# FFN hand-over from the last up-projection pair to the first down pass: product order, operand loads, engine schedules and the final hidden-tile turn

A Trainium2 kernel in raw Bass, reviewed for correctness before it was run.

## The reference

~~~python
import math
import jax, jax.numpy as jnp
from jax import lax
import numpy as np
D_MODEL = 1024
BATCH = 1
SEQ = 1024
DEPTH = 2
N_A = max(1, DEPTH // 2)
N_B = DEPTH - N_A
D_CONV = D_MODEL
CONV_K = 3
N_HEADS = 16
HEAD_DIM = D_MODEL // N_HEADS
D_ATTN = N_HEADS * HEAD_DIM
Q_BLOCK = 128
EPS = 1e-6
def rmsnorm(x, g):
    xf = x.astype(jnp.float32)
    y = xf * lax.rsqrt(jnp.mean(xf * xf, axis=-1, keepdims=True) + EPS)
    return (y * g.astype(jnp.float32)).astype(x.dtype)
def modulation(c, w, b, n):
    m = jax.nn.silu(c) @ w + b
    return jnp.split(m, n, axis=-1)
def modulated_norm(x, g, shift, scale):
    return rmsnorm(x, g) * (1.0 + scale[:, None, :]) + shift[:, None, :]
def causal_dwconv(u, w):
    return lax.conv_general_dilated(
        u, w[:, None, :].astype(u.dtype), window_strides=(1,),
        padding=[(CONV_K - 1, 0)], dimension_numbers=("NWC", "WIO", "NWC"),
        feature_group_count=u.shape[-1])
def short_conv_layer(x, c, mod_w, mod_b, norm_g, w_in, conv_w, w_out):
    shift, scale, gate = modulation(c, mod_w, mod_b, 3)
    h = modulated_norm(x, norm_g, shift, scale)
    proj = h @ w_in
    b_gate, c_gate, u, z = jnp.split(proj, 4, axis=-1)
    y = b_gate * causal_dwconv(c_gate * u, conv_w)
    y = y * jax.nn.silu(z)
    return x + gate[:, None, :] * (y @ w_out)
def stick_breaking_attention(q, k, v):
    seq = q.shape[2]
    inv_sqrt_d = 1.0 / math.sqrt(q.shape[-1])
    outs = []
    for i in range(seq // Q_BLOCK):
        q0 = i * Q_BLOCK
        kend = q0 + Q_BLOCK
        qb = q[:, :, q0:kend].astype(jnp.float32)
        kb = k[:, :, :kend].astype(jnp.float32)
        vb = v[:, :, :kend]
        z = jnp.einsum('bhqd,bhkd->bhqk', qb, kb) * inv_sqrt_d
        qpos = q0 + jnp.arange(Q_BLOCK)[:, None]
        kpos = jnp.arange(kend)[None, :]
        mask = kpos < qpos
        log_beta = jax.nn.log_sigmoid(z)
        log_1m_beta = jnp.where(mask, log_beta - z, 0.0)
        suffix = lax.cumsum(log_1m_beta, axis=3, reverse=True) - log_1m_beta
        a = jnp.where(mask, jnp.exp(log_beta + suffix), 0.0)
        outs.append(jnp.einsum('bhqk,bhkd->bhqd', a.astype(vb.dtype), vb))
    return jnp.concatenate(outs, axis=2)
def split_heads(t):
    b, s, _ = t.shape
    return t.reshape(b, s, N_HEADS, HEAD_DIM).transpose(0, 2, 1, 3)
def stick_breaking_layer(x, c, k, v, mod_w, mod_b, norm_g, w_qz, w_out):
    shift, scale, gate = modulation(c, mod_w, mod_b, 3)
    h = modulated_norm(x, norm_g, shift, scale)
    proj = h @ w_qz
    q, z = jnp.split(proj, 2, axis=-1)
    o = stick_breaking_attention(split_heads(q), k, v)
    b, _, s, _ = o.shape
    o = o.transpose(0, 2, 1, 3).reshape(b, s, D_ATTN)
    o = o * jax.nn.silu(z)
    return x + gate[:, None, :] * (o @ w_out)
def first_inputs(seed: int = 0) -> dict:
    key = jax.random.key(seed)
    ks = jax.random.split(key, 20)
    D = D_MODEL
    nrm = lambda k, shape, s: jax.random.normal(k, shape, jnp.float32) * s
    return {
        "x": nrm(ks[0], (BATCH, SEQ, D), 1.0),
        "c": nrm(ks[1], (BATCH, D), 1.0),
        "a_mod_w": nrm(ks[2], (N_A, D, 3 * D), 0.02),
        "a_mod_b": nrm(ks[3], (N_A, 3 * D), 0.01),
        "a_norm_g": 1.0 + nrm(ks[4], (N_A, D), 0.02),
        "a_w_in": nrm(ks[5], (N_A, D, 4 * D_CONV), D ** -0.5),
        "a_conv_w": nrm(ks[6], (N_A, CONV_K, D_CONV), CONV_K ** -0.5),
        "a_w_out": nrm(ks[7], (N_A, D_CONV, D), D_CONV ** -0.5),
        "kv_mod_w": nrm(ks[8], (D, 2 * D), 0.02),
        "kv_mod_b": nrm(ks[9], (2 * D,), 0.01),
        "kv_norm_g": 1.0 + nrm(ks[10], (D,), 0.02),
        "w_kv": nrm(ks[11], (D, 2 * D_ATTN), D ** -0.5),
        "b_mod_w": nrm(ks[12], (N_B, D, 3 * D), 0.02),
        "b_mod_b": nrm(ks[13], (N_B, 3 * D), 0.01),
        "b_norm_g": 1.0 + nrm(ks[14], (N_B, D), 0.02),
        "b_w_qz": nrm(ks[15], (N_B, D, 2 * D_ATTN), D ** -0.5),
        "b_w_out": nrm(ks[16], (N_B, D_ATTN, D), D_ATTN ** -0.5),
        "final_norm_g": 1.0 + nrm(ks[17], (D,), 0.02),
    }
def first_block(x, c, a_mod_w, a_mod_b, a_norm_g, a_w_in, a_conv_w, a_w_out,
              kv_mod_w, kv_mod_b, kv_norm_g, w_kv,
              b_mod_w, b_mod_b, b_norm_g, b_w_qz, b_w_out, final_norm_g):
    k = v = None
    for layer in range(DEPTH):
        if layer < N_A:
            x = short_conv_layer(x, c, a_mod_w[layer], a_mod_b[layer], a_norm_g[layer],
                                 a_w_in[layer], a_conv_w[layer], a_w_out[layer])
        else:
            if layer == N_A:
                kv_shift, kv_scale = modulation(c, kv_mod_w, kv_mod_b, 2)
                hkv = modulated_norm(x, kv_norm_g, kv_shift, kv_scale)
                k_flat, v_flat = jnp.split(hkv @ w_kv, 2, axis=-1)
                k, v = split_heads(k_flat), split_heads(v_flat)
            j = layer - N_A
            x = stick_breaking_layer(x, c, k, v, b_mod_w[j], b_mod_b[j], b_norm_g[j],
                                     b_w_qz[j], b_w_out[j])
    return rmsnorm(x, final_norm_g)
DEPTH_2 = 1
CHUNK = 64
POOL_WINDOWS = (2, 4, 8, 16)
N_POOL_GROUPS = len(POOL_WINDOWS)
POOL_GROUP_DIM = D_MODEL // 8
POOL_DIM = N_POOL_GROUPS * POOL_GROUP_DIM
N_HEADS_2 = 8
HEAD_DIM_2 = D_MODEL // 16
V_HEAD_DIM = 2 * HEAD_DIM_2
QK_DIM = N_HEADS_2 * 2 * HEAD_DIM_2
V_DIM = N_HEADS_2 * V_HEAD_DIM
IN_DIM = POOL_DIM + 2 * QK_DIM + V_DIM
D_FF = 4 * D_MODEL
N_BRANCHES = 2
def rmsnorm_2(x, g):
    xf = x.astype(jnp.float32)
    y = xf * lax.rsqrt(jnp.mean(xf * xf, axis=-1, keepdims=True) + EPS)
    return (y * g.astype(jnp.float32)).astype(x.dtype)
def head_rmsnorm(x, g):
    xf = x.astype(jnp.float32)
    return xf * lax.rsqrt(jnp.mean(xf * xf, axis=-1, keepdims=True) + EPS) * g.astype(jnp.float32)
def alibi_slopes(n):
    return jnp.asarray(np.array([2.0 ** (-8.0 * (i + 1) / n) for i in range(n)], dtype=np.float32))
def pool_mixer(u, w_grp, scale):
    B, S, _ = u.shape
    uf = u.astype(jnp.float32).reshape(B, S, N_POOL_GROUPS, POOL_GROUP_DIM)
    csum = jnp.pad(jnp.cumsum(uf, axis=1), ((0, 0), (1, 0), (0, 0), (0, 0)))
    t = jnp.arange(S)
    pooled = []
    for g, w in enumerate(POOL_WINDOWS):
        lo = jnp.maximum(t + 1 - w, 0)
        win_sum = csum[:, 1:, g] - csum[:, lo, g]
        cnt = (t + 1 - lo).astype(jnp.float32)
        pooled.append(win_sum / cnt[None, :, None])
    mixed = jnp.stack(pooled, axis=2) - uf
    y = jnp.einsum('bsgc,gcd->bsgd', mixed, w_grp.astype(jnp.float32))
    return (y.reshape(B, S, POOL_DIM) * scale.astype(jnp.float32)).astype(u.dtype)
def diff_attention(q, k, v, g_q, g_k, lam, g_sub, lambda_init):
    B, S = q.shape[0], q.shape[1]
    qn = head_rmsnorm(q, g_q) * (HEAD_DIM_2 ** -0.5)
    kn = head_rmsnorm(k, g_k)
    vf = v.astype(jnp.float32)
    lam = lam.astype(jnp.float32)
    slopes = alibi_slopes(N_HEADS_2)
    pos = jnp.arange(S)
    key_chunk = pos // CHUNK
    nb = S // Q_BLOCK
    q_blocks = qn.reshape(B, nb, Q_BLOCK, N_HEADS_2, 2, HEAD_DIM_2).transpose(1, 0, 2, 3, 4, 5)
    q_pos = pos.reshape(nb, Q_BLOCK)
    neg = jnp.finfo(jnp.float32).min
    def block(args):
        qblk, qp = args
        s = jnp.einsum('bqhid,bkhid->bihqk', qblk, kn)
        dist = jnp.abs(qp[:, None] - pos[None, :]).astype(jnp.float32)
        bias = -slopes[:, None, None] * dist
        allowed = key_chunk[None, :] <= (qp // CHUNK)[:, None]
        s = jnp.where(allowed, s + bias, neg)
        p = jax.nn.softmax(s, axis=-1)
        a = p[:, 0] - lam * p[:, 1]
        return jnp.einsum('bhqk,bkhe->bqhe', a, vf)
    o = lax.map(block, (q_blocks, q_pos))
    o = o.transpose(1, 0, 2, 3, 4).reshape(B, S, N_HEADS_2, V_HEAD_DIM)
    o = head_rmsnorm(o, g_sub) * (1.0 - lambda_init)
    return o.reshape(B, S, V_DIM).astype(v.dtype)
def second_inputs(seed: int = 0) -> dict:
    key = jax.random.key(seed)
    ks = jax.random.split(key, 20)
    f32 = jnp.float32
    def nrm(k, shape, fan_in):
        return jax.random.normal(k, shape, f32) * (fan_in ** -0.5)
    def gain(k, shape):
        return 1.0 + 0.05 * jax.random.normal(k, shape, f32)
    return {
        "x": jax.random.normal(ks[0], (BATCH, SEQ, D_MODEL), f32),
        "g_mix": gain(ks[1], (DEPTH_2, D_MODEL)),
        "w_in": nrm(ks[2], (DEPTH_2, D_MODEL, IN_DIM), D_MODEL),
        "w_pool_grp": nrm(ks[3], (DEPTH_2, N_POOL_GROUPS, POOL_GROUP_DIM, POOL_GROUP_DIM), POOL_GROUP_DIM),
        "pool_scale": gain(ks[4], (DEPTH_2, POOL_DIM)),
        "g_q": gain(ks[5], (DEPTH_2, HEAD_DIM_2)),
        "g_k": gain(ks[6], (DEPTH_2, HEAD_DIM_2)),
        "lambda_qk": 0.1 * jax.random.normal(ks[7], (DEPTH_2, 4, HEAD_DIM_2), f32),
        "g_sub": gain(ks[8], (DEPTH_2, V_HEAD_DIM)),
        "w_branch_pool": nrm(ks[9], (DEPTH_2, POOL_DIM, D_MODEL), POOL_DIM),
        "w_branch_attn": nrm(ks[10], (DEPTH_2, V_DIM, D_MODEL), V_DIM),
        "w_gate": nrm(ks[11], (DEPTH_2, D_MODEL, N_BRANCHES * D_MODEL), D_MODEL),
        "b_gate": 0.01 * jax.random.normal(ks[12], (DEPTH_2, N_BRANCHES * D_MODEL), f32),
        "w_out": nrm(ks[13], (DEPTH_2, D_MODEL, D_MODEL), D_MODEL),
        "g_ffn": gain(ks[14], (DEPTH_2, D_MODEL)),
        "w_up": nrm(ks[15], (DEPTH_2, D_MODEL, D_FF), D_MODEL),
        "w_down": nrm(ks[16], (DEPTH_2, D_FF, D_MODEL), D_FF),
    }
def second_block(x, g_mix, w_in, w_pool_grp, pool_scale, g_q, g_k, lambda_qk, g_sub,
              w_branch_pool, w_branch_attn, w_gate, b_gate, w_out, g_ffn, w_up, w_down):
    B, S, _ = x.shape
    for l in range(DEPTH_2):
        lambda_init = 0.8 - 0.6 * math.exp(-0.3 * l)
        h = rmsnorm_2(x, g_mix[l])
        z = h @ w_in[l]
        u_pool = z[..., :POOL_DIM]
        q = z[..., POOL_DIM:POOL_DIM + QK_DIM].reshape(B, S, N_HEADS_2, 2, HEAD_DIM_2)
        k = z[..., POOL_DIM + QK_DIM:POOL_DIM + 2 * QK_DIM].reshape(B, S, N_HEADS_2, 2, HEAD_DIM_2)
        v = z[..., POOL_DIM + 2 * QK_DIM:].reshape(B, S, N_HEADS_2, V_HEAD_DIM)
        y_pool = pool_mixer(u_pool, w_pool_grp[l], pool_scale[l])
        lq = lambda_qk[l].astype(jnp.float32)
        lam = jnp.exp(jnp.sum(lq[0] * lq[1])) - jnp.exp(jnp.sum(lq[2] * lq[3])) + lambda_init
        y_attn = diff_attention(q, k, v, g_q[l], g_k[l], lam, g_sub[l], lambda_init)
        gates = jax.nn.sigmoid(h @ w_gate[l] + b_gate[l])
        merged = (gates[..., :D_MODEL] * (y_pool @ w_branch_pool[l])
                  + gates[..., D_MODEL:] * (y_attn @ w_branch_attn[l]))
        x = x + merged @ w_out[l]
        h2 = rmsnorm_2(x, g_ffn[l])
        x = x + jnp.square(jax.nn.relu(h2 @ w_up[l])) @ w_down[l]
    return x
def setup_inputs(seed=0):
    out = dict(first_inputs(seed))
    for name, value in second_inputs(seed + 1).items():
        if name != "x":
            out[name + "_2"] = value
    return out
def reference(
    x, c, a_mod_w, a_mod_b, a_norm_g, a_w_in, a_conv_w, a_w_out, kv_mod_w, kv_mod_b, kv_norm_g,
    w_kv, b_mod_w, b_mod_b, b_norm_g, b_w_qz, b_w_out, final_norm_g, g_mix_2, w_in_2,
    w_pool_grp_2, pool_scale_2, g_q_2, g_k_2, lambda_qk_2, g_sub_2, w_branch_pool_2,
    w_branch_attn_2, w_gate_2, b_gate_2, w_out_2, g_ffn_2, w_up_2, w_down_2,
):
    x = first_block(
        x, c, a_mod_w, a_mod_b, a_norm_g, a_w_in, a_conv_w, a_w_out, kv_mod_w, kv_mod_b,
        kv_norm_g, w_kv, b_mod_w, b_mod_b, b_norm_g, b_w_qz, b_w_out, final_norm_g,
    )
    return second_block(
        x, g_mix_2, w_in_2, w_pool_grp_2, pool_scale_2, g_q_2, g_k_2, lambda_qk_2, g_sub_2,
        w_branch_pool_2, w_branch_attn_2, w_gate_2, b_gate_2, w_out_2, g_ffn_2, w_up_2,
        w_down_2,
    )
_drawn_inputs = setup_inputs
def setup_inputs(seed=0):
    import zlib
    import numpy as np
    out = dict(_drawn_inputs(seed))
    spreads = {}
    factors = {'a_mod_b': 3.24,
     'a_norm_g': 3.092,
     'kv_mod_b': 8.0,
     'kv_norm_g': 8.0,
     'b_mod_b': 7.354,
     'b_norm_g': 8.0,
     'g_k_2': 3.519,
     'g_sub_2': 2.973,
     'b_gate_2': 8.0,
     'pool_scale_2': 3.918}
    for name, (base, spread) in spreads.items():
        noise = np.random.default_rng([zlib.crc32(name.encode()), seed]).standard_normal(out[name].shape)
        drawn = base * np.exp(spread * noise) if base else spread * noise
        out[name] = __import__('jax').numpy.asarray(drawn.astype(out[name].dtype))
    for name, factor in factors.items():
        out[name] = (out[name] * factor).astype(out[name].dtype)
    return out
~~~

## The kernel before

This version passed the check below.

Parts that the change does not touch are left out, as marked.

~~~python
from contextlib import ExitStack
import numpy as np
import concourse.bass as bass
from concourse import mybir
F32 = mybir.dt.float32
F32R = mybir.dt.float32r
ALU = mybir.AluOpType
ACT = mybir.ActivationFunctionType
AX_X = mybir.AxisListType.X
ds = bass.ds
P = 128
D = 1024
S = 1024
KT = D // P
ST = S // P
HALF = 512
DFF = 4 * D
FFQ = DFF // D
EPS = 1e-6
HD = 64
BIG = 2.0 ** 100
C_AIN = 0
C_AOUT = C_AIN + 4 * KT
C_KV = C_AOUT + KT
C_QZ = C_KV + 2 * KT
C_BOUT = C_QZ + 2 * KT
C_POOL = C_BOUT + KT
C_GA = C_POOL + 4
GA_LATE = 3
GA_FIRST = KT - GA_LATE
C_GRP = C_GA + GA_FIRST
C_GP = C_GRP + 1
GP_AT = (2, 3, (C_GP + 1) % 2, 2)
C_QKV2 = C_GP + 2 * KT
C_GA2 = C_QKV2 + 3 * KT
C_AB = C_GA2 + GA_LATE
C_WO = C_AB + KT
C_FF = C_WO + KT
N_CHUNKS = C_FF + FFQ * 2 * KT
DOWN = FFQ * KT
UPS = DFF // (2 * P)
N_MODS_A = 2 * KT
N_MODS = 8 * KT
MODS_J = (N_MODS - N_MODS_A) // KT
_V = {}
# ... lines 46 to 51 left out
NV = _n
K_ID, K_TRI, K_BD, K_DIST, K_LAM = 0, 128, 256, 384, 384 + S
NC_ = K_LAM + 4 * HD
POOL_W = (2, 4, 8, 16)
PADW = 16
LAMBDA_INIT = 0.2
_USES = (("ain", 16, 16, 0), ("aout", 4, 4, 0), ("kv", 8, 8, 8), ("qz", 0, 65, 64),
         ("bout", 4, 4, 0), ("pool", 2 - C_POOL % 2, 2 - (C_POOL + 1) % 2, 0), ("ga", 3, 2, 0), ("gp", 8, 8, 0),
         ("qkv2", 23 + GA_LATE, 1, 0), ("ab", 4, 4, 0), ("wo", 3 + C_WO % 2, 4 - C_WO % 2, 1), ("ff", 16, 16, 0))
USED = {}
# ... lines 62 to 71 left out
FILL = {name: KT * n for n, name in enumerate(("a", "kv", "qz", "y", "mix", "ab", "ffn"))}
SCALED = {name: KT * n for n, name in enumerate(("a", "kv", "qz", "mix"))}
SQ = {"aout": KT - 1, "bout": 2 * KT - 1, "wo": 4 * KT - 1}
class Links:
# ... lines 76 to 78 left out
    def round(self, i, per):
        self.i, self.per, self.k = i, per, 0
    def end(self, rounds):
        assert self.k == self.per, (self.k, self.per)
        self.n += self.per * rounds
# ... lines 84 to 94 left out
GROUPS = np.cumsum([len(range(0, t + 1, 4)) for t in range(ST)]).tolist()
NG = GROUPS[-1]
D_LAST = ((0, 0), (2, 0), (2, 3), (0, 2), (2, 0), (2, 1), (2, 4), (2, 2))
D_STEPS = (0, 2, 4, 2, 3, 5, 3, 5)
D_FIRST = (0, 3, 3, 2, 3, 5, 3, 5)
GROUP_BLOCKS = [[blocks_of(t, g) for g in range(1 + t // 4)] for t in range(ST)]
B_FILL = ((0, 7, 2, 0, 1), (0, 1, 1, 0, 0), (1, 8, 3, 0, 0), (0, 5, 3, 1, 0),
          (2, 11, 0, 0, 2), (0, 6, 2, 0, 0), (4, 4, 8, 0, 0), (6, 11, 1, 4, 2))
B_FIRST = ((0, 0, 0, 0, 0), (0, 4, 2, 0, 0), (0, 4, 2, 0, 0), (0, 4, 2, 0, 0),
           (0, 4, 2, 0, 0), (0, 9, 3, 0, 0), (0, 10, 2, 0, 4), (0, 18, 2, 0, 0))
B_FIRST_HALF = {4: 1, 6: 2, 7: 3}
U_BANK = (2, 3, 4, 5, 6, 0, 1)
U_FREE = (0, 1, 7, 2, 4, 6, 8)
U_SUM = {2: 1, 3: 2, 4: 3, 5: 4}
R_STORED = (0, 1, 3, 4, 2, 5, 6)
DOWNS = 2 * FFQ * KT // 2
PASS = KT // 2
R_TURN = {2: 1, 3: 2, 5: 3, 6: 4}
B_HALF = {2: 0, 4: 1, 6: 2, 7: 3}
B_LAST = ((0, 4, 2, 0, 0), (0, 4, 2, 0, 0), (0, 4, 2, 0, 0), (0, 4, 2, 0, 0),
          (0, 6, 2, 0, 0), (0, 6, 2, 0, 0), (0, 6, 2, 0, 0), (0, 0, 0, 0, 0))
B_LAST_HALF = {3: 0, 6: 1}
NB = 2 * NG
PAIR_GROUPS = [(t, h, g) for t in range(ST) for h in range(2) for g in range(len(GROUP_BLOCKS[t]))]
# ... lines 119 to 127 left out
def block_kernel(nc, xt, cb, vecs, consts, mods, wst, out):
    with ExitStack() as ctx:
        def sem(name):
            return ctx.enter_context(nc.semaphore(name))
# ... lines 132 to 138 left out
        X_AT = at[0]
        X = place("X", KT * S)
        at[0] = (at[0] + 127) // 128 * 128
        HH = place("HH", KT * S, F32R)
        HL_AT = at[0]
        HL = place("HL", KT * S, F32R)
        WR0 = place("WR0", D)
        WR0_AT = at[0] - 4 * D
        WH = [place(f"WH{i}", D, F32R) for i in range(2)]
        WH_AT = [at[0] - 8 * D, at[0] - 4 * D]
        WL = [place(f"WL{i}", D, F32R) for i in range(2)]
        WL_AT = [at[0] - 8 * D, at[0] - 4 * D]
        VEC = place("VEC", NV)
        at[0] = (at[0] + 127) // 128 * 128
        MOD_AT = at[0]
        MOD = place("MOD", N_MODS)
        COEF = place("COEF", 4 * KT + 32)
        IDF = place("IDF", P)
        TRF = place("TRF", P)
        IDR = place("IDR", P, F32R)
        TRIR = place("TRIR", P, F32R)
        IDRS = place("IDRS", P, F32R)
        TRIRS = place("TRIRS", P, F32R)
        ONES = place("ONES", P)
        SM = place("SM", 16)
        EPSC = place("EPSC", 1)
        EPSQ = place("EPSQ", 1)
        GFE = place("GFE", KT)
        NLAM = place("NLAM", 1)
# ... lines 168 to 170 left out
        TMP, TMP_AT = [], []
# ... lines 172 to 175 left out
        T = [t[:, 0:S] for t in TMP]
        TP = TMP[4][:, PADW:]
        SCR0 = at[0]
        CB = T[1]
        MRAW = nc.alloc_sbuf_tensor_at("MRAW", [P, 2 * KT * D], F32, offset=(SCR0 + 127) // 128 * 128)
        MR = [T[0], nc.alloc_sbuf_tensor_at("MR1", [P, D], F32, offset=(SCR0 + 127) // 128 * 128 + 4 * S * 7)[:, :]]
        XSQ = nc.alloc_sbuf_tensor_at("XSQ", [P, KT * S], F32, offset=HL_AT)
        WR1 = nc.alloc_sbuf_tensor_at("WR1", [P, D], F32, offset=HL_AT - 4 * S)
        AE = [nc.alloc_sbuf_tensor_at(f"AE{i}", [P, S], F32, offset=(SCR0 + 127) // 128 * 128 + 4 * S * (6 + i)) for i in range(2)]
        WR3 = nc.alloc_sbuf_tensor_at("WR3", [P, D], F32, offset=(SCR0 + 127) // 128 * 128 + 4 * S)
        GH = place("GH", KT * S, F32R)
        GL = place("GL", KT * S, F32R)
        GL_AT = at[0] - 4 * KT * S
        r = [SCR0]
        KSH, KSL = (place(n, S, F32R, r) for n in ("KSH", "KSL"))
        VS = place("VS", S, F32, r)
        VST = place("VST", S, F32, r)
        r = [SCR0]
        YPH = place("YPH", 4 * S, F32R, r)
        YPL = place("YPL", 4 * S, F32R, r)
        MXH = place("MXH", 4 * S, F32R, r)
        MXL = place("MXL", 4 * S, F32R, r)
# ... lines 198 to 204 left out
        B_KV = r[0]
        bKH, bKL = ([place(f"b{n}{i}", S, F32R, r) for i in range(2)] for n in ("KH", "KL"))
        bV = [place(f"bV{i}", S, F32, r) for i in range(2)]
        XAT = (X_AT + 127) // 128 * 128
# ... lines 209 to 215 left out
        STG = {name: [nc.alloc_sbuf_tensor_at(f"STG{name}{i}", [P, S], F32, offset=at + 4 * S * n)
# ... lines 217 to 219 left out
        ATT = (ATT0 + 127) // 128 * 128
        dQH, dQL, dKH, dKL = ([place(f"d{n}{i}", S, F32R, r) for i in range(2)] for n in ("QH", "QL", "KH", "KL"))
        dV, dVR = ([place(f"d{n}{i}", S, F32, r) for i in range(2)] for n in ("V", "VR"))
        GAS = [nc.alloc_sbuf_tensor_at(f"GAS{i}", [P, S], F32, offset=ATT + (8 + 2 * i) * 4 * S) for i in range(2)]
# ... lines 224 to 232 left out
        U_RAW = [[kt_at(XAT, 4 * i + m) for m in range(2)] for i in range(2)]
        U_RAW = [[at_bytes(f"uRAW{i}{m}", a, D) for m, a in enumerate(pair)] for i, pair in enumerate(U_RAW)]
        u_slots = (TMP_AT[0], kt_at(XAT, 2), kt_at(XAT, 3), WR0_AT, WH_AT[1], WL_AT[1], TMP_AT[2])
        UH = [at_bytes(f"uH{i}", a, HALF, F32R) for i, a in enumerate(u_slots)]
        UL = [at_bytes(f"uL{i}", a + 4 * HALF, HALF, F32R) for i, a in enumerate(u_slots)]
        UT = [at_bytes(f"uT{i}", a, S) for i, a in enumerate((WH_AT[0], WL_AT[0]))]
        ext = [HL_AT - 4 * S, HL_AT + 4 * S * (KT - 1)]
        D_RAW = [at_bytes(f"dRAW{i}", kt_at(XAT, i), S) for i in range(2)]
        d_slots = [a + 4 * HALF * i for a in (*ext, kt_at(XAT, 4), kt_at(XAT, 5)) for i in range(2) if (a, i) != (ext[1], 1)]
        DH = [at_bytes(f"dH{i}", a, HALF // 2, F32R) for i, a in enumerate(d_slots)]
        DL = [at_bytes(f"dL{i}", a + 2 * HALF, HALF // 2, F32R) for i, a in enumerate(d_slots)]
        DLF = [at_bytes(f"dLF{i}", a + 2 * HALF, HALF // 2) for i, a in enumerate(d_slots)]
# ... lines 245 to 248 left out
        DM = [[at_bytes(f"dM{m}{i}", d_sums[7 * m + (i + 6) % 7 if m == 2 else 7 * m + i], HALF) for i in range(7)]
              for m in range(PASS)]
        ULF = [at_bytes(f"uLF{i}", a + 4 * HALF, HALF) for i, a in enumerate(u_slots)]
        HHF, HLF, GHF, GLF = (at_bytes(n, a, KT * S) for n, a in
                              (("HHF", HL_AT - 4 * KT * S), ("HLF", HL_AT), ("GHF", GL_AT - 4 * KT * S), ("GLF", GL_AT)))
        UC = [at_bytes(f"uC{i}", kt_at(XAT, 6 + i), S) for i in range(2)]
        UQ = [at_bytes(f"uQ{i}", TMP_AT[1 + 2 * i], S) for i in range(2)]
        r = [MOD_AT]
        dBD = place("dBD", P, F32, r)
        PS = ctx.enter_context(nc.psum_tensor("PS", [P, 8 * HALF], F32))
        PAIR = [PS[:, p * S:(p + 1) * S] for p in range(4)]
        OSUM = (S + HALF, 2 * S + HALF)
        OSUM_LAST = (2 * S, 2 * S + HALF)
        TB = 3 * S
        OB = 3 * S + HALF
        def scratch(name):
            return nc.dram_tensor(name, [KT, P, S], F32, kind="Internal").ap()
        k_hi, k_lo = (scratch(n) for n in ("k_hi", "k_lo"))
        x_f = scratch("x_f")
        hid = nc.dram_tensor("hid", [UPS, 7, P, HALF], F32, kind="Internal").ap()
# ... lines 269 to 412 left out
        dn_e = sem("dn_e")
        r_g = sem("r_g")
        r_t = sem("r_t")
        r_hi = sem("r_hi")
        r_lo = sem("r_lo")
        wo_read = sem("wo_read")
        ss_half = sem("ss_half")
        ld_up = [sem(f"ld_up{i}") for i in range(2)]
        up_s = sem("up_s")
        up_hi = sem("up_hi")
        up_lo = sem("up_lo")
        up_p = sem("up_p")
        up_c = sem("up_c")
        up_e = sem("up_e")
        up_q = sem("up_q")
        st_h = [sem(f"st_h{i}") for i in range(2)]
        dn_o = sem("dn_o")
        st_out = sem("st_out")
        st_x = sem("st_x")
        ld_xr = sem("ld_xr")
        x_new = sem("x_new")
        block = ctx.enter_context(nc.Block())
        @block.sync
        def _(sp):
            def load_w(c, at=None):
# ... lines 438 to 609 left out
            def load_down(t):
                e, m = t // PASS, t % PASS
                for n in range(2):
                    at = C_FF + e // 2 * 2 * KT + KT + 2 * m + n
                    cols = slice(e % 2 * HALF, (e % 2 + 1) * HALF)
                    sp.dma_start(D_RAW[t % 2][:, n * HALF:(n + 1) * HALF], wst[at][:, cols]).then_inc(ld_up[t % 2], 16)
            def load_right(e, i):
                sp.dma_start(unit(e % 2, i, plain=True).rearrange("p (k c) -> p k c", c=HALF),
                             hid[2 * e:2 * e + 2, R_STORED[i]].rearrange("k p c -> p k c")).then_inc(ld_k[i], 16)
# ... lines 619 to 621 left out
            def store_halves(n):
# ... lines 623 to 625 left out
                sp.dma_start(hid[n, 1:3].rearrange("j p c -> p j c"),
                             UQ[1][:, :].rearrange("p (j c) -> p j c", c=HALF)).then_inc(st_h[1], 16)
            def store_turned(n):
                for i in range(2):
                    sp.wait_ge(up_t, 4 * n + 2 * i + 2)
# ... lines 631 to 640 left out
                    sp.wait_ge(sq, SQ["wo"] + c)
                    load_up(c // 4)
            for n in range(UPS - 1):
                if n < UPS - 2:
                    sp.wait_ge(up_lo, 7 * (n + 1))
                    load_up(n + 2)
                if n:
                    store_turned(n - 1)
                store_halves(n)
            sp.wait_ge(up_lo, 7 * (UPS - 1))
            load_down(0)
            load_down(1)
            end = 7 * (UPS - 1)
            sp.wait_ge(up_p, end + 1)
            load_right(0, 0)
            store_turned(UPS - 2)
            for i in range(1, 4):
                sp.wait_ge(up_p, end + i + 1)
                load_right(0, i)
            load_sums(0)
            for i in range(4, 7):
                sp.wait_ge(up_p, end + i + 1)
                load_right(0, i)
            store_halves(UPS - 1)
            load_sums(1)
            sp.wait_ge(up_lo, 7 * (UPS + 1))
            load_down(2)
            sp.wait_ge(up_p, 7 * UPS)
            load_right(1, 0)
            load_right(1, 1)
            for m in range(2):
                sp.wait_ge(st_h[m], 16 * UPS)
            store_turned(UPS - 1)
            load_sums(2)
            load_right(1, 2)
            load_right(1, 3)
            sp.wait_ge(st_t, 32 * UPS)
            load_sums(3)
            for t in range(DOWNS):
                e, m = t // PASS, t % PASS
                if 0 < t < DOWNS - 2:
                    sp.wait_ge(up_lo, 7 * (UPS + t + 1))
                    load_down(t + 2)
                if t == 1:
                    for i in range(4, 7):
                        load_right(1, i)
                if m == 0 and 0 < e < DOWNS // PASS - 1:
                    sp.wait_ge(up_p, 7 * (UPS + t))
                    for i in range(7):
                        load_right(e + 1, i)
                if e == DOWNS // PASS - 1:
                    for n, (i, c, h) in enumerate(((1, 0, 0), (4, 0, 1), (5, 1, 1), (6, 1, 0))):
# ... lines 693 to 696 left out
        def _(pe):
# ... lines 698 to 703 left out
            def step(c, slot, pair, RH, RL, k, nk=KT, read=None):
                if k == 0:
                    pe.wait_ge(w_hi, c + 1)
                    pe.wait_ge(w_lo, c + 1)
                b = slice(k * P, (k + 1) * P)
                last = mm3(pair * S, WH[slot][:, b], WL[slot][:, b], RH, RL, k, k == 0, k == nk - 1)
                if k == nk - 1:
# ... lines 711 to 785 left out
            def kv_chunks(i, first=False, final=False):
                def turn_values():
# ... lines 788 to 792 left out
                    for t in range(ST):
                        b = slice(t * P, (t + 1) * P)
                        last = pe.transpose(PS[:, 2 * S + t * P:2 * S + (t + 1) * P], VST[:, b], IDF[:, :])
                    last.then_inc(kv_t, 1)
# ... lines 797 to 823 left out
            def attention_b(j, par, fill=True, first=False):
# ... lines 825 to 837 left out
                def scores(t):
                    n = (t + 1) * P
                    q = slice(t * P, (t + 1) * P)
                    diag = slice(t * P, (t + 1) * P)
                    for h in range(2):
                        pe.wait_ge(free[1 + h], ST * j + (u[1 + h] + t))
                    for i, (l, rr) in enumerate(((bQH, bKH), (bQH, bKL), (bQL, bKH))):
                        for c0 in range(0, n, HALF):
                            w = min(HALF, n - c0)
                            for h in range(2):
                                rows, base = slice(h * HD, (h + 1) * HD), (1 + h) * S
                                pe.matmul(PS[:, base + c0:base + c0 + w], l[par][rows, q], rr[par][rows, c0:c0 + w],
                                          start=i == 0, stop=i == 2 and c0 + w < n)
                    for ident, tri in ((IDR, TRIR), (IDRS, TRIRS)):
                        for h in range(2):
                            rows, base = slice(h * HD, (h + 1) * HD), (1 + h) * S
                            last = pe.matmul(PS[:, base + t * P:base + (t + 1) * P], ident[rows, :], tri[rows, :],
                                             start=False, stop=ident is IDRS)
# ... lines 856 to 984 left out
            def turn_values(j, par):
                pe.wait_ge(d_v, j + 1)
                for t in range(ST):
                    b = slice(t * P, (t + 1) * P)
                    last = pe.transpose(PS[:, b], dVR[par][:, b], IDF[:, :])
                last.then_inc(d_vt, 1)
# ... lines 991 to 1005 left out
            def attention_d(j, par, fill=True, first=False):
# ... lines 1007 to 1016 left out
                def scores(s):
                    n = (s + 1) * P
                    q = slice(s * P, (s + 1) * P)
                    if s == 4 and not first:
                        pe.wait_ge(d_lo, j)
# ... lines 1022 to 1027 left out
                    for i, (l, rr) in enumerate(parts):
                        for c0 in range(0, n, HALF):
                            w = min(HALF, n - c0)
                            for m in range(2):
                                rows, base = slice(m * HD, (m + 1) * HD), (1 + m) * S
                                last = pe.matmul(PS[:, base + c0:base + c0 + w], l[par][rows, q], rr[par][rows, c0:c0 + w],
                                                 start=i == 0, stop=i == 2)
# ... lines 1035 to 1112 left out
            for k in range(KT):
                step(C_WO + KT - 1, s1, s1, GH, GL, k, read=wo_read)
            def product(i, kps):
                for kp in kps:
                    w = slice(kp * P, (kp + 1) * P)
                    for n, (l, low) in enumerate(((UH, False), (UH, True), (UL, False))):
                        last = pe.matmul(up_bank(i), l[i][:, w], right(i, kp, low),
                                         start=kp == 0 and n == 0, stop=kp == 3 and n == 2)
                return last
            def half_squares(h):
                pe.matmul(PS[:, 7 * HALF:8 * HALF], ONES[:, :], T[1][:, h * HALF:(h + 1) * HALF],
                          start=True, stop=True).then_inc(ss, 1)
            def up_pair(n):
                for i in range(7):
                    pe.wait_ge(up_hi, 7 * n + (i + 1))
                    pe.wait_ge(up_lo, 7 * n + (i + 1))
                    if i:
                        pe.wait_ge(up_e, 9 * (n - 1) + U_FREE[i])
                    else:
                        pe.wait_ge(up_c, n)
                    product(i, range(4)).then_inc(up_p, 1)
            pe.wait_ge(r_lo, 14)
            for kp in range(2):
                for i in range(7):
                    if kp == 0:
# ... lines 1138 to 1141 left out
                        if i == 5:
                            pe.wait_ge(free[s1], u[s1] + KT // 2)
                        pe.wait_ge(up_hi, i + 1)
                        pe.wait_ge(up_lo, i + 1)
                    product(i, (kp,))
            pe.wait_ge(sq_added, SQ["wo"] + KT)
            half_squares(0)
            pe.wait_ge(r_lo, 21)
            for i in range(7):
                product(i, (2,))
                pe.wait_ge(r_lo, 21 + i + 1)
                product(i, (3,)).then_inc(up_p, 1)
                if i == 2:
                    pe.wait_ge(ss_half, 1)
                    half_squares(1)
            with pe.Fori(0, (UPS - 2) // 2) as i:
                for m in range(2):
                    up_pair(2 * i + (1 + m))
            up_pair(UPS - 1)
            def down_product(i, e):
                for kp in range(2):
                    w = slice(kp * P, (kp + 1) * P)
                    for n, (l, low) in enumerate(((DH, False), (DH, True), (DL, False))):
                        last = pe.matmul(up_bank(i), l[i][:, w], right(i, kp + 2 * e, low),
                                         start=kp == 0 and n == 0, stop=kp == 1 and n == 2)
                return last
            def down_pass(first_t, units, e, first=False):
                for m in range(PASS):
                    t = first_t + m
                    for i in range(7):
                        pe.wait_ge(up_hi, 7 * t + (7 * UPS + i + 1))
                        pe.wait_ge(up_lo, 7 * t + (7 * UPS + i + 1))
                        if m == 0:
                            pe.wait_ge(r_lo, units + (i + 1))
                        if not (first and m == 0):
                            pe.wait_ge(dn_e, 7 * t + (i - 6))
                        elif i:
                            pe.wait_ge(up_e, 9 * (UPS - 1) + U_FREE[i])
                        else:
                            pe.wait_ge(up_c, UPS)
                        down_product(i, e).then_inc(up_p, 1)
            down_pass(0, 28, 0, first=True)
            with pe.Fori(0, DOWNS // PASS // 2 - 1) as i:
# ... lines 1185 to 1188 left out
        def _(act):
# ... lines 1190 to 1254 left out
            for h in range(2):
                rows, other = slice(h * HD, (h + 1) * HD), slice((1 - h) * HD, (2 - h) * HD)
                act.activation(IDRS[rows, :], IDF[other, :], ACT.Identity)
                act.activation(TRIRS[rows, :], TRF[other, :], ACT.Identity)
# ... lines 1259 to 1623 left out
            def up_weights_hi(n, par, half, i, first=False):
                if i in U_SUM:
                    act.wait_ge(up_s, 4 * n + U_SUM[i])
                    act.activation(UH[i][:, :], ULF[i][:, :], ACT.Identity).then_inc(up_hi, 1)
                    return
                act.wait_ge(ld_up[par], 32 * half + 32)
                if not first:
                    act.wait_ge(up_p, 7 * (n - 1) + (i + 1))
                elif i == 1:
                    act.wait_ge(xf_move[1], 32)
                elif i == 6:
                    act.wait_ge(sq_added, SQ["wo"] + KT - 1)
                src = alternate(U_RAW[par][1 if i == 6 else 0], 1 if i else 0)
                act.activation(by_blocks(UH[i]), src, ACT.Identity).then_inc(up_hi, 1)
            for c in range(KT - 2):
                wait_new(c)
# ... lines 1640 to 1665 left out
            def first_copy(n, first=False):
                act.wait_ge(up_p, 7 * n + 1)
                if first:
                    act.wait_ge(r_lo, 28)
                else:
                    act.wait_ge(up_e, 9 * (n - 1) + 2)
                act.activation(P1C, up_bank(0), ACT.Identity).then_inc(up_c, 1)
            def hidden(n, m, first=False):
                act.wait_ge(up_e, 9 * n + (5 + 4 * m))
                if not first:
                    act.wait_ge(st_h[m], 16 * n)
                    act.wait_ge(up_t, 4 * n)
                act.activation(UQ[m][:, :], UC[m][:, :], ACT.Square).then_inc(up_q, 1)
            def unit_hi(loads, e, i):
                act.wait_ge(ld_k[i], loads)
                act.activation(unit(e, i), unit(e, i, plain=True), ACT.Identity).then_inc(r_hi, 1)
            def down_weights_hi(t, par, half, i):
                if i in (2, 5):
                    act.wait_ge(dn_s, 2 * t + (1 if i == 2 else 2))
                elif i in (3, 4):
                    act.wait_ge(up_s, 2 * t + (4 * UPS + i - 2))
                else:
                    act.wait_ge(ld_up[par], 32 * half + (16 * UPS + 32))
                    if isinstance(t, int) and t == 0:
                        act.wait_ge(up_lo, 7 * UPS)
                    else:
                        act.wait_ge(up_p, 7 * t + (7 * UPS + i - 6))
                src = DLF[i][:, :] if i in U_SUM else down_block(par, 1 if i == 6 else 0, 1 if i else 0)
                dst = DH[i][:, :] if i in U_SUM else by_blocks(DH[i])
                act.activation(dst, src, ACT.Identity).then_inc(up_hi, 1)
            def up_pair(n, par, half, first=False):
                if not first:
                    first_copy(n)
# ... lines 1699 to 1705 left out
            act.activation(TP[:, 0:HALF], PS[:, 7 * HALF:8 * HALF], ACT.Ln, bias=EPSC[:, 0:1], scale=1.0 / D).then_inc(ss_half, 1)
            first_copy(0, first=True)
            for i in range(2):
                up_weights_hi(1, 1, 0, i)
            act.wait_ge(ss, 6)
            act.activation(TP[:, HALF:S], PS[:, 7 * HALF:8 * HALF], ACT.Ln, bias=EPSC[:, 0:1], scale=1.0 / D).then_inc(ss_half, 1)
            act.wait_ge(ss_half, 2)
            act.activation(TP, TP, ACT.Exp, scale=-0.5).then_inc(rs, 1)
            up_pair(0, 1, 0, first=True)
            with act.Fori(0, (UPS - 2) // 2) as i:
                for m in range(2):
                    up_pair(2 * i + (1 + m), m, i + 1)
            first_copy(UPS - 1)
            for i in range(3):
                down_weights_hi(0, 0, 0, i)
            unit_hi(48, 0, 0)
            unit_hi(48, 0, 1)
            for i in range(3, 5):
                down_weights_hi(0, 0, 0, i)
            hidden(UPS - 1, 0)
            unit_hi(48, 0, 2)
            unit_hi(48, 0, 3)
            for i in range(5, 7):
                down_weights_hi(0, 0, 0, i)
            unit_hi(48, 0, 4)
            hidden(UPS - 1, 1)
            unit_hi(48, 0, 5)
            unit_hi(48, 0, 6)
            def down_pass(t, half, loads, e, last=False):
                for m in range(PASS):
                    if last and m == PASS - 1:
                        return
                    for i in range(7):
                        down_weights_hi(t + (m + 1), (m + 1) % 2, half + (m + 1) // 2, i)
                    if not last:
                        for i in ((0, 1), (2, 3), (4, 5), (6,))[m]:
                            unit_hi(loads, 1 - e, i)
            down_pass(0, 0, 64, 0)
            with act.Fori(0, DOWNS // PASS // 2 - 1) as i:
                down_pass(2 * PASS * i + PASS, 4 * i + 2, 32 * i + 80, 1)
# ... lines 1746 to 1748 left out
        def _(dve):
# ... lines 1750 to 1886 left out
            with dve.Fori(1, KT) as j:
                input_products(j)
            links.end(KT)
            add_bias(N_MODS_A, N_MODS)
            coefficients(4 * KT, "kv_g", KT)
# ... lines 1892 to 1935 left out
            def attention_b(j, par, fill=True, first=False):
# ... lines 1937 to 1954 left out
                def outputs(t):
# ... lines 1956 to 1962 left out
                    dve.wait_ge(b_av, ST // 2 * j + (t + 1) // 2)
                    dve.tensor_tensor(y, PS[:, o:end], y, ALU.mult).then_inc(b_o, 1)
                def evict(i):
                    cols = slice(i % 2 * HALF, (i % 2 + 1) * HALF)
# ... lines 1967 to 2134 left out
            with dve.Fori(0, (KT - 2) // 2) as i:
                links.round(i, 2 * 4 * ST)
                for m in range(2):
                    attention_d(2 * i + (1 + m), 1 - m)
            links.end((KT - 2) // 2)
            attention_d(KT - 1, 1, fill=False)
            for n in range(KT):
# ... lines 2142 to 2197 left out
            turn_right(2, 6)
            for i in (2, 3, 5, 6):
                right_lo(2, i)
            for i in R_TURN:
                turn_right(3, i)
            square_added(KT - 1)
            for i in range(7):
                right_lo(3, i)
            def unit_lo(done, e, i):
                dve.wait_ge(r_hi, done + (i + 1))
                low(unit(e, i, low=True), unit(e, i, plain=True), unit(e, i)).then_inc(r_lo, 1)
            def turn_hidden(n, first=False):
                lower, upper = slice(0, HALF), slice(HALF, S)
                dve.wait_ge(up_q, 2 * n + 2)
                if not first:
                    dve.wait_ge(st_t, 32 * n)
                dve.tensor_tensor(UT[0][:, lower], UQ[0][:, upper], UQ[0][:, lower], ALU.subtract).then_inc(up_t, 1)
                dve.wait_ge(up_t, 4 * n + 1)
                dve.tensor_tensor(UT[0][:, upper], UQ[1][:, upper], UT[0][:, lower], ALU.subtract).then_inc(up_t, 1)
                dve.tensor_tensor(UT[1][:, lower], UQ[1][:, upper], UQ[0][:, upper], ALU.subtract).then_inc(up_t, 1)
                dve.wait_ge(up_t, 4 * n + 2)
                dve.tensor_tensor(UT[1][:, upper], UQ[1][:, lower], UT[0][:, upper], ALU.subtract).then_inc(up_t, 1)
            def down_sum(t, par, half, i, first=False):
                if first:
                    dve.wait_ge(up_lo, 7 * UPS)
                else:
                    dve.wait_ge(up_p, 7 * t + (7 * UPS + i - 6))
                if i == 2:
                    dve.wait_ge(ld_up[par], 32 * half + (16 * UPS + 32))
                    one, two, op = down_block(par, 1, 0), down_block(par, 1, 1), ALU.add
                else:
                    one, two, op = down_block(par, 0, 0), down_block(par, 1, 0), ALU.subtract
                dve.tensor_tensor(by_blocks(DLF[i]), one, two, op).then_inc(dn_s, 1)
            def relu_scaled(n, m):
                dve.scalar_tensor_tensor(out=UC[m][:, :], in0=UC[m][:, :], scalar=0.0, in1=TP,
                                         op0=ALU.max, op1=ALU.mult).then_inc(up_e, 1)
            def up_pair(n, first=False, second=False, last=False):
                def fill(at):
                    if at == 0 and not first:
                        turn_hidden(n - 1, first=second)
                    if not last:
                        return
                    if at == 0:
                        down_sum(0, 0, 0, 2, first=True)
                    if at == 1:
                        down_sum(0, 0, 0, 5, first=True)
                    for i in ((), (0, 1), (), (2, 3), (4, 5, 6))[at]:
                        unit_lo(28, 0, i)
                e = 9 * n
                lower, upper = slice(0, HALF), slice(HALF, S)
                dve.wait_ge(up_p, 7 * n + 2)
                dve.wait_ge(up_c, n + 1)
                if first:
                    dve.wait_ge(xf_move[3], 32)
                else:
                    dve.wait_ge(up_q, 2 * n - 1)
                dve.tensor_tensor(UC[0][:, lower], up_bank(1), P1C, ALU.add).then_inc(up_e, 1)
                fill(0)
                dve.wait_ge(up_p, 7 * n + 4)
                dve.tensor_tensor(U2, up_bank(3), P1C, ALU.add).then_inc(up_e, 1)
                dve.wait_ge(up_e, e + 2)
                dve.tensor_tensor(UC[0][:, upper], up_bank(2), U2, ALU.add).then_inc(up_e, 1)
                fill(1)
                dve.wait_ge(up_p, 7 * n + 5)
                dve.wait_ge(up_e, e + 3)
                dve.tensor_tensor(UC[0][:, upper], up_bank(4), UC[0][:, upper], ALU.add).then_inc(up_e, 1)
                if first:
                    dve.wait_ge(rs, 4)
                dve.wait_ge(up_e, e + 4)
                relu_scaled(n, 0)
                fill(2)
                dve.wait_ge(up_p, 7 * n + 6)
                dve.tensor_tensor(U3, up_bank(5), U2, ALU.add).then_inc(up_e, 1)
                if not first:
                    dve.wait_ge(up_q, 2 * n)
                dve.wait_ge(up_e, e + 6)
                dve.tensor_tensor(UC[1][:, upper], up_bank(2), U3, ALU.add).then_inc(up_e, 1)
                fill(3)
                dve.wait_ge(up_p, 7 * n + 7)
                dve.tensor_tensor(UC[1][:, lower], up_bank(6), U3, ALU.add).then_inc(up_e, 1)
                dve.wait_ge(up_e, e + 8)
                relu_scaled(n, 1)
                fill(4)
            up_pair(0, first=True)
            up_pair(1, second=True)
            with dve.Fori(1, (UPS - 2) // 2) as i:
                for m in range(2):
                    up_pair(2 * i + m)
            up_pair(UPS - 2)
            up_pair(UPS - 1, last=True)
            def down_add(t, m, i, first=False):
                dve.wait_ge(up_p, 7 * t + (7 * UPS + i + 1))
                if first and i in (0, 2, 3):
                    ins = dve.tensor_copy(DM[m][i][:, :], up_bank(i))
# ... lines 2292 to 2294 left out
            def down_pass(t, half, done, e, first=False):
                for m in range(PASS):
# ... lines 2297 to 2300 left out
                        if m == 3:
                            dve.wait_ge(st_t, 32 * UPS)
                        links(dve.tensor_tensor(DM[m][6][:, :], DM[m][6][:, :], DM[m][5][:, :], ALU.subtract))
                    else:
                        dve.wait_ge(dn_e, 7 * (t + m) - 21)
                    for i in range(3):
                        down_add(t + m, m, i, first)
                    down_sum(t + (m + 1), (m + 1) % 2, half + (m + 1) // 2, 2)
                    for i in range(3, 6):
                        down_add(t + m, m, i, first)
                    down_sum(t + (m + 1), (m + 1) % 2, half + (m + 1) // 2, 5)
                    if first and m == 0:
                        turn_hidden(UPS - 1)
                    down_add(t + m, m, 6, first)
                    for i in ((0, 1), (2, 3), (4, 5), (6,))[m]:
                        unit_lo(done, 1 - e, i)
            down_pass(0, 0, 35, 0, first=True)
            with dve.Fori(0, DOWNS // PASS // 2 - 1) as i:
                down_pass(2 * PASS * i + PASS, 4 * i + 2, 14 * i + 42, 1)
                down_pass(2 * PASS * i + 2 * PASS, 4 * i + 4, 14 * i + 49, 0)
            dve.wait_ge(dn_e, 7 * (DOWNS - PASS))
            for m in range(PASS):
                t = DOWNS - PASS + m
                a = [x[:, :] for x in DM[m]]
                def add(i):
# ... lines 2326 to 2333 left out
                if m < PASS - 1:
                    down_sum(t + 1, (m + 1) % 2, (t + 1) // 2, 2)
                add(3)
                links(both(a[0], a[0], a[3]))
# ... lines 2338 to 2342 left out
                if m < PASS - 1:
                    down_sum(t + 1, (m + 1) % 2, (t + 1) // 2, 5)
                both(a[5], a[0], a[2]).then_inc(dn_o, 1)
                add(6)
                both(a[6], a[6], a[0]).then_inc(dn_o, 1)
        @block.gpsimd
        def _(pool):
# ... lines 2350 to 2407 left out
            def up_weights(n, par, first=False):
                (a11, a12), (a21, a22) = [[alternate(raw, j) for j in range(2)] for raw in U_RAW[par]]
                def lo(i, src=None):
                    pool.wait_ge(up_hi, 7 * n + (i + 1))
                    pool.tensor_tensor(by_blocks(UL[i]), by_blocks(ULF[i]) if src is None else src,
                                       by_blocks(UH[i]).bitcast(F32), ALU.subtract).then_inc(up_lo, 1)
                def combine(i, one, two, op, back=None):
                    if not first:
                        pool.wait_ge(up_p, 7 * (n - 1) + (i + 1))
                    if back:
                        pool.wait_ge(up_s, 4 * n + back)
# ... lines 2419 to 2441 left out
            def down_weights(t, par):
                (a11, a12), (_, a22) = [[down_block(par, n, j) for j in range(2)] for n in range(2)]
                def lo(i, src=None):
                    pool.wait_ge(up_hi, 7 * t + (7 * UPS + i + 1))
                    pool.tensor_tensor(by_blocks(DL[i]), by_blocks(DLF[i]) if src is None else src,
                                       by_blocks(DH[i]).bitcast(F32), ALU.subtract).then_inc(up_lo, 1)
                def combine(i, one, two):
                    if isinstance(t, int) and t == 0:
                        pool.wait_ge(up_lo, 7 * UPS)
                    else:
                        pool.wait_ge(up_p, 7 * t + (7 * UPS + i - 6))
                    if i == 3:
                        pool.wait_ge(dn_s, 2 * t + 1)
# ... lines 2455 to 2478 left out
def kernel(**inputs):
# ... lines 2480 to 2539 left out
    args = [nc.dram_tensor(n, a.shape, F32, kind="ExternalInput").ap() for n, a in arrays.items()]
    out = nc.dram_tensor("out", [KT, P, S], F32, kind="ExternalOutput").ap()
# ... lines 2542 to 2545 left out
~~~

## The change

The last up-projection pair is run as two sweeps over the seven products, contraction tiles 0 and 1 first and then 2 and 3. A new semaphore, `up_half`, tells the sync engine that the first half of each right operand has been read. The down pass's first units can then be loaded, rounded and split while the tensor engine is still on the second sweep. ScalarE and VectorE work is reordered to match, and the last `turn_hidden` is divided over two steps of the first down pass.

~~~diff
--- before.py
+++ after.py
@@ -421,8 +421,9 @@
         up_s = sem("up_s")
         up_hi = sem("up_hi")
         up_lo = sem("up_lo")
         up_p = sem("up_p")
+        up_half = sem("up_half")
         up_c = sem("up_c")
         up_e = sem("up_e")
         up_q = sem("up_q")
         st_h = [sem(f"st_h{i}") for i in range(2)]
@@ -649,19 +650,15 @@
                 store_halves(n)
             sp.wait_ge(up_lo, 7 * (UPS - 1))
             load_down(0)
             load_down(1)
-            end = 7 * (UPS - 1)
-            sp.wait_ge(up_p, end + 1)
-            load_right(0, 0)
-            store_turned(UPS - 2)
-            for i in range(1, 4):
-                sp.wait_ge(up_p, end + i + 1)
+            for i in range(7):
+                sp.wait_ge(up_half, i + 1)
                 load_right(0, i)
+                if i == 2:
+                    store_turned(UPS - 2)
+            sp.wait_ge(up_p, 7 * (UPS - 1) + 1)
             load_sums(0)
-            for i in range(4, 7):
-                sp.wait_ge(up_p, end + i + 1)
-                load_right(0, i)
             store_halves(UPS - 1)
             load_sums(1)
             sp.wait_ge(up_lo, 7 * (UPS + 1))
             load_down(2)
@@ -1156,9 +1153,19 @@
                     half_squares(1)
             with pe.Fori(0, (UPS - 2) // 2) as i:
                 for m in range(2):
                     up_pair(2 * i + (1 + m))
-            up_pair(UPS - 1)
+            n = UPS - 1
+            for i in range(7):
+                pe.wait_ge(up_hi, 7 * n + (i + 1))
+                pe.wait_ge(up_lo, 7 * n + (i + 1))
+                if i:
+                    pe.wait_ge(up_e, 9 * (n - 1) + U_FREE[i])
+                else:
+                    pe.wait_ge(up_c, n)
+                product(i, (0, 1)).then_inc(up_half, 1)
+            for i in range(7):
+                product(i, (2, 3)).then_inc(up_p, 1)
             def down_product(i, e):
                 for kp in range(2):
                     w = slice(kp * P, (kp + 1) * P)
                     for n, (l, low) in enumerate(((DH, False), (DH, True), (DL, False))):
@@ -1714,24 +1721,24 @@
             up_pair(0, 1, 0, first=True)
             with act.Fori(0, (UPS - 2) // 2) as i:
                 for m in range(2):
                     up_pair(2 * i + (1 + m), m, i + 1)
+            for i in range(2):
+                down_weights_hi(0, 0, 0, i)
+            for i in range(4):
+                unit_hi(48, 0, i)
+                if i == 1:
+                    down_weights_hi(0, 0, 0, 2)
             first_copy(UPS - 1)
-            for i in range(3):
-                down_weights_hi(0, 0, 0, i)
-            unit_hi(48, 0, 0)
-            unit_hi(48, 0, 1)
-            for i in range(3, 5):
-                down_weights_hi(0, 0, 0, i)
+            down_weights_hi(0, 0, 0, 3)
+            unit_hi(48, 0, 4)
+            down_weights_hi(0, 0, 0, 4)
+            unit_hi(48, 0, 5)
+            down_weights_hi(0, 0, 0, 5)
+            unit_hi(48, 0, 6)
+            down_weights_hi(0, 0, 0, 6)
             hidden(UPS - 1, 0)
-            unit_hi(48, 0, 2)
-            unit_hi(48, 0, 3)
-            for i in range(5, 7):
-                down_weights_hi(0, 0, 0, i)
-            unit_hi(48, 0, 4)
             hidden(UPS - 1, 1)
-            unit_hi(48, 0, 5)
-            unit_hi(48, 0, 6)
             def down_pass(t, half, loads, e, last=False):
                 for m in range(PASS):
                     if last and m == PASS - 1:
                         return
@@ -2206,15 +2213,20 @@
             def unit_lo(done, e, i):
                 dve.wait_ge(r_hi, done + (i + 1))
                 low(unit(e, i, low=True), unit(e, i, plain=True), unit(e, i)).then_inc(r_lo, 1)
             def turn_hidden(n, first=False):
+                turn_first(n, first)
+                turn_second(n)
+            def turn_first(n, first=False):
                 lower, upper = slice(0, HALF), slice(HALF, S)
                 dve.wait_ge(up_q, 2 * n + 2)
                 if not first:
                     dve.wait_ge(st_t, 32 * n)
                 dve.tensor_tensor(UT[0][:, lower], UQ[0][:, upper], UQ[0][:, lower], ALU.subtract).then_inc(up_t, 1)
                 dve.wait_ge(up_t, 4 * n + 1)
                 dve.tensor_tensor(UT[0][:, upper], UQ[1][:, upper], UT[0][:, lower], ALU.subtract).then_inc(up_t, 1)
+            def turn_second(n):
+                lower, upper = slice(0, HALF), slice(HALF, S)
                 dve.tensor_tensor(UT[1][:, lower], UQ[1][:, upper], UQ[0][:, upper], ALU.subtract).then_inc(up_t, 1)
                 dve.wait_ge(up_t, 4 * n + 2)
                 dve.tensor_tensor(UT[1][:, upper], UQ[1][:, lower], UT[0][:, upper], ALU.subtract).then_inc(up_t, 1)
             def down_sum(t, par, half, i, first=False):
@@ -2232,20 +2244,24 @@
                 dve.scalar_tensor_tensor(out=UC[m][:, :], in0=UC[m][:, :], scalar=0.0, in1=TP,
                                          op0=ALU.max, op1=ALU.mult).then_inc(up_e, 1)
             def up_pair(n, first=False, second=False, last=False):
                 def fill(at):
-                    if at == 0 and not first:
+                    if at == 0 and not first and not last:
                         turn_hidden(n - 1, first=second)
                     if not last:
                         return
-                    if at == 0:
-                        down_sum(0, 0, 0, 2, first=True)
-                    if at == 1:
-                        down_sum(0, 0, 0, 5, first=True)
-                    for i in ((), (0, 1), (), (2, 3), (4, 5, 6))[at]:
-                        unit_lo(28, 0, i)
+                    if at in (0, 2):
+                        unit_lo(28, 0, 4 + at // 2)
+                    if at == 4:
+                        unit_lo(28, 0, 6)
                 e = 9 * n
                 lower, upper = slice(0, HALF), slice(HALF, S)
+                if last:
+                    turn_hidden(n - 1)
+                    down_sum(0, 0, 0, 2, first=True)
+                    down_sum(0, 0, 0, 5, first=True)
+                    for i in range(4):
+                        unit_lo(28, 0, i)
                 dve.wait_ge(up_p, 7 * n + 2)
                 dve.wait_ge(up_c, n + 1)
                 if first:
                     dve.wait_ge(xf_move[3], 32)
@@ -2309,9 +2325,11 @@
                     for i in range(3, 6):
                         down_add(t + m, m, i, first)
                     down_sum(t + (m + 1), (m + 1) % 2, half + (m + 1) // 2, 5)
                     if first and m == 0:
-                        turn_hidden(UPS - 1)
+                        turn_first(UPS - 1)
+                    if first and m == 1:
+                        turn_second(UPS - 1)
                     down_add(t + m, m, 6, first)
                     for i in ((0, 1), (2, 3), (4, 5), (6,))[m]:
                         unit_lo(done, 1 - e, i)
             down_pass(0, 0, 35, 0, first=True)
~~~

## The check

The check is the build for the chip, then a run in the instruction-level simulator with its race detector on. The run must end, and the outputs must be finite and agree with the reference within bounds. The ways it can end:

A. it passes
B. a data race: two accesses to the same memory (SBUF, PSUM or DRAM) that nothing orders, a PSUM bank conflict among them
C. a semaphore race: a wait that different increments can meet, or an increment or clear that is not ordered with a wait and can change what the wait sees
D. deadlock or hang: instructions wait on each other for ever, whether the build finds the cycle, the simulator stops, or the run times out
E. NaN or inf turns up in an output or on the way
F. wrong values: finite, but they differ from the reference by more than the check allows
G. a read of memory that was never written or still holds another tile's data, or an access out of bounds
H. the build refuses the kernel: no space, an operand or instruction that the hardware rules do not allow, or a check of the builder such as low-precision accumulation
I. the chip stops the program with an error

## The review, before the run

Constants used: `UPS` = 16, so the last pair is n = 15. `up_p` stands at 105 before it and at 112 after it.

**Right operands, units (0, i).** `product(i, (0, 1))` reads `right(i, 0..1)`. The down pass reads `right(i, kp + 2 * e, low)`, so unit (0, i) is exactly those two tiles. `load_right(0, i)` follows `sp.wait_ge(up_half, i + 1)`, and only PE increments `up_half`, in order. `unit_hi` then waits on `ld_k[i]` and `unit_lo` on `r_hi`. The second sweep reads units (1, i), whose reload still waits for `up_p` 112. Safe.

**PSUM.** Seven accumulation groups are open at once, each in its own bank of `U_BANK`. `start` is set only at kp 0 and `stop` only at kp 3, as the first pair already does. The PSUM page of the Trainium skill makes the cleared region one bank, so no group disturbs another. The waits `9 * (n - 1) + U_FREE[i]` and `up_c` precede the first write of each bank. Safe.

**Counts.** `up_half` gets 7 and `up_p` gets 7. `r_hi` and `r_lo` run 28 to 35 in index order. `dn_s` gets 2. `up_t` still gets 4 per pair.

**Deadlock.**
- DVE runs `turn_hidden(14)`, two `down_sum`s and `unit_lo` 0 to 3 before it needs `up_c` 16.
- ACT runs `unit_hi` 0 to 3 before `first_copy(15)`. It needs only SP's loads, `up_lo` 112 and `dn_s` 1.
- SP's `store_turned(14)` at i = 2 needs `up_t` 60, which DVE gives first.
- `unit_lo` 4, 5 and 6 need ACT work placed ahead of `hidden(15, ·)`.
- `store_turned(15)` now waits until m = 1. `load_sums(1)`, `load_down(2)` and `load_right(1, 0..1)` are already issued by then.

No cycle found.

**Down weights written early.** DH and DL 0 to 2 sit in the `ext` tiles, and 3 to 6 in tiles 4 and 5, which are `U_RAW[1]`. All are gated by `up_lo` 112, directly or through `dn_s` and `up_s`. Safe.

**Split turn.** `turn_second(15)` reads UQ and UT[0] and writes UT[1]. `load_sums(2)` still follows `store_turned(15)`, and `load_sums(3)` still follows `st_t`. `load_sums(1)` already preceded the turn, so its tiles are not UQ. Safe as far as shown.

**Least trusted: `load_sums(0)`.** It fills the residual halves of `DM[0]`. The first pass copies into i = 0, 2, 3 and adds into the others, so i = 1, 4, 5, 6 are loaded.
- The old code issued it after `up_p` reached end + 4, with products 0 to 3 complete. The new code waits only for `sp.wait_ge(up_p, 7 * (UPS - 1) + 1)`, which is product 0 complete.
- In the new order all seven products still read their weights during the second sweep. `product(2, (2, 3))` reads UH[2] and UL[2]; `product(3, (2, 3))` reads UH[3] and UL[3].
- `d_sums` is not shown. `DM` needs 28 half tiles, or 14 tiles. The seven `u_slots` plus UC, UQ and UT give 13, so the weight slots must be reused.
- If `d_sums` takes the `u_slots` halves in order, entries 1, 4, 5, 6 are UL[0], UH[2], UL[2], UH[3]. That is free exactly at end + 4, where the old call stood.
- At end + 1 only slot 0 is free. Four loaded halves would fit only if the rest lay in always-idle memory, and there is little of it.

The DMA can therefore overwrite UH[2], UL[2] and UH[3] while PE still has to read them. SP's earlier `up_half` waits cover only the first sweep. The hidden definition of `load_sums` has room for a header, a loop and a DMA, so a wait inside it is unlikely. The race detector should report this before any value is compared.

**Others.** One more semaphore could exceed the limit, but nothing suggests it. Numerics are unchanged: the order of accumulation inside each bank is the same.

Chances: A 27, B 62, C 2, D 3, E 1, F 2, G 1, H 2, I 0.
Forecast: B

## The result

The version failed with a data race.

~~~text
RaceCondition: Single-core race (core 0)
WRITE(dM01_202) without proper synchronization with prior op READ(uL1_170) which is PE instruction #11242, but this WRITE is only synchronized with PE instructions through #11236. The current op is SDMA packets on HWDGE queue of SP (qSPDynamicHW) engines 0,1,2,3,4,5,6,7,8,9,10,11,12,13,14,15 (#471 on engine 0).
Prior Instruction I-7820 :  PE Matmult out=[dt.float32@PS_set+1536:[[4096, 128], [1, 512]]] in=[dt.float32r@GH_86_set+1536:[[8192, 128], [1, 512]], dt.float32r@uL1_170_set+384:[[512, 128], [1, 128]]] start_tensor_calc=False stop_tensor_calc=True tile_size=(128, 128) tile_position=(0, 0)  update:S[up_p]++1
Current Instruction I-1118 :  SP DMACopy wait:S[up_p]>=106 out=[dt.float32@dM01_202_set:[[512, 128], [1, 512]]] in=[dt.float32@x_f_set:[[1024, 128], [1, 512]]] queue=qSPDynamicHW mode=Copy oob_is_err=True cce_op=AluOpType.bypass single_packet=False ant_dge_precooked=True  update:S[xf_move0]+=16
~~~

## The repair

A later version passed the same check. Against the failing version:

~~~diff
--- before.py
+++ after.py
@@ -650,19 +650,19 @@
                 store_halves(n)
             sp.wait_ge(up_lo, 7 * (UPS - 1))
             load_down(0)
             load_down(1)
             for i in range(7):
                 sp.wait_ge(up_half, i + 1)
                 load_right(0, i)
                 if i == 2:
                     store_turned(UPS - 2)
-            sp.wait_ge(up_p, 7 * (UPS - 1) + 1)
+            sp.wait_ge(up_p, 7 * (UPS - 1) + 4)
             load_sums(0)
             store_halves(UPS - 1)
             load_sums(1)
             sp.wait_ge(up_lo, 7 * (UPS + 1))
             load_down(2)
             sp.wait_ge(up_p, 7 * UPS)
             load_right(1, 0)
             load_right(1, 1)
             for m in range(2):
~~~

## Why

**The fault.** The sync engine issues `load_sums(0)` behind `sp.wait_ge(up_p, 7 * (UPS - 1) + 1)`. `UPS` is 16, so the wait is for 106. The tool prints the same condition on the DMA: `wait:S[up_p]>=106`. That DMA fills `dM01`, which is `DM[0][1]`, from `x_f`.

Before the last pair `up_p` stands at 105. The tensor engine first runs `product(i, (0, 1)).then_inc(up_half, 1)` for all seven products, then `product(i, (2, 3)).then_inc(up_p, 1)` for all seven. A value of 106 therefore means that product 0 has finished and nothing more about the second sweep. Products 1 to 6 may still have their tiles 2 and 3 to read.

**The message.** The earlier access is a matmul that reads `uL1` at offset 384, columns 384 to 511, which is kp = 3 of `UL[1]`. It writes `PS` at 1536, bank 3, which is `U_BANK[1]`. It has `stop_tensor_calc=True` and carries the `up_p` update. So it is the last matmul of `product(1, (2, 3))`, the one that takes `up_p` to 107.

The numbers agree. Each `product(i, (2, 3))` issues two kp times three, or six, matmuls. #11242 minus #11236 is six, so #11236 is the last matmul of product 0 and supplies the 106. The write is ordered after product 0 and not after product 1, while `DM[0][1]` shares bytes with `UL[1]`. The lines that fill `d_sums` are left out, but the report itself shows the overlap.

**How the change opened it.** The old code as printed had no wait of its own for `load_sums(0)`. It inherited one from the loop above it, whose last trip (i = 3) waited for `end + i + 1`, that is 109. The change moved the right-operand loads onto `up_half`, so the inherited wait disappeared. The wait written in its place was three products short of it. The `up_half` waits cannot fill the gap, because they cover only the reads of tiles 0 and 1 of each weight block.

**The repair.** One line changes: `+ 1` becomes `+ 4`, so the wait is for 109. Products end in order on one engine, and `product(3, (2, 3))` takes `up_p` to 109. By then the first sweep and the second sweep of products 0 to 3 have read `UH[0..3]` and `UL[0..3]` for the last time. `UL[1]` is among them, so the write is ordered after #11242.

This cures the race: the DMA now starts only once the bytes are dead. It restores the threshold of the version that passed, and the repaired version passes with the race detector on. The split into two sweeps, `up_half`, the reordered ScalarE and VectorE work and the divided turn all stay in the repaired version, so none of them had to be undone to cure it.

**Not settled.** The tool's message names one conflict. Which weight slots the other loaded tiles of `DM[0]` cover is not shown. Neither is whether 107 or 108 would have been enough (not run). The cost of the later load was not measured.

## On a chip

Yes, it could do harm: nothing orders the DMA against the second-sweep matmuls of product 1, so values from `x_f` may land in `UL[1]` before product 1 has finished reading it, and the output could then be wrong with no error. The Trainium skill's overview page calls unsynchronised access to the same memory a real hazard. Whether the DMA would win that race on a given run is not shown.

## The review in hindsight

The review chose the right letter and the right line. The deciding step was to compare the old inherited threshold with the new one: "The old code issued it after `up_p` reached end + 4", while the new code "waits only for" product 0. It then inferred from a count of half tiles that `DM` must reuse the weight slots, although the layout lines are left out.

One detail was off. The review guessed that the loaded entries 1, 4, 5, 6 lie on UL[0], UH[2], UL[2], UH[3], and so named UH[2], UL[2] and UH[3] as the bytes overwritten. The report puts `dM01` on `uL1`, so entry 1 itself was already in conflict, with product 1. The layout guess was marked as conditional, though the sentence that names the three buffers was not; the forecast of a race did not depend on which slots they were. Whether the other three named buffers were also hit is not shown.

## What to carry to other kernels

When a load is moved out from behind a loop of waits, write down the highest value those waits had reached, because the load may have relied on it without saying so. When one pass over operands is split into two sweeps, ask of each buffer which sweep reads it last: the right-operand halves were free after the first sweep, while the weights were free only product by product in the second. A new "half done" semaphore can free at most what that half reads for the last time. Check a reused buffer by its address and not by its name, since here `DM[0][1]` and `UL[1]` share bytes.
